# A change to a kernel

A Trainium2 kernel in Tile. Each change is traced through the code before it is run; then its result is given, and at the end why.

## The inputs

From the reference program:

~~~python
D_MODEL = 1024
BATCH = 1
SEQ = 1024
DEPTH = 2
DEC_BATCH = 1
DEC_SEQ = 32
PAST_LEN = 128
CHUNK = 64
N_A = DEPTH // 2
N_B = DEPTH - N_A
D_MIX = D_MODEL
CONV_W = 3
N_HEADS = 16
HEAD_DIM = D_MODEL // N_HEADS
D_ATT = N_HEADS * HEAD_DIM
D_FF = 2816
Q_BLOCK = 128
EPS = 1e-6
kernel_name = "yoco_shortconv_fox_convffn_step"
_drawn_inputs = setup_inputs
def setup_inputs(seed: int = 0) -> dict:
    key = jax.random.key(seed)
    ks = jax.random.split(key, 24)
    f32 = jnp.float32
    nrm = lambda k, shape, s: jax.random.normal(k, shape, f32) * s
    gain = lambda k, shape: 1.0 + 0.01 * jax.random.normal(k, shape, f32)
    w_kv = nrm(ks[9], (D_MODEL, 2 * D_ATT + N_HEADS), D_MODEL ** -0.5)
    w_kv = w_kv.at[:, 2 * D_ATT:].multiply(0.1)
    return {
        "x_prompt": nrm(ks[0], (BATCH, SEQ, D_MODEL), 1.0),
        "x_sample": nrm(ks[1], (DEC_BATCH, DEC_SEQ, D_MODEL), 1.0),
        "state_conv_a": nrm(ks[2], (N_A, DEC_BATCH, CONV_W - 1, D_MIX), 1.0),
        "state_ffn_conv": nrm(ks[3], (DEPTH, DEC_BATCH, CONV_W - 1, 2 * D_FF), 1.0),
        "cache_k": nrm(ks[4], (DEC_BATCH, PAST_LEN, N_HEADS, HEAD_DIM), 1.0),
        "cache_v": nrm(ks[5], (DEC_BATCH, PAST_LEN, N_HEADS, HEAD_DIM), 1.0),
        "cache_logf": jax.nn.log_sigmoid(4.0 + 0.1 * jax.random.normal(ks[6], (DEC_BATCH, PAST_LEN, N_HEADS), f32)),
        "a_norm": gain(ks[7], (N_A, D_MODEL)),
        "w_a_in": nrm(ks[8], (N_A, D_MODEL, 3 * D_MIX), D_MODEL ** -0.5),
        "a_conv_w": nrm(ks[10], (N_A, CONV_W, D_MIX), CONV_W ** -0.5),
        "w_a_out": nrm(ks[11], (N_A, D_MIX, D_MODEL), D_MIX ** -0.5),
        "kv_norm": gain(ks[12], (D_MODEL,)),
        "w_kv": w_kv,
        "b_f": 4.0 + 0.1 * jax.random.normal(ks[13], (N_HEADS,), f32),
        "b_norm": gain(ks[14], (N_B, D_MODEL)),
        "w_q": nrm(ks[15], (N_B, D_MODEL, D_ATT), D_MODEL ** -0.5),
        "w_o": nrm(ks[16], (N_B, D_ATT, D_MODEL), D_ATT ** -0.5),
        "ffn_norm": gain(ks[17], (DEPTH, D_MODEL)),
        "w_ffn_up": nrm(ks[18], (DEPTH, D_MODEL, 2 * D_FF), D_MODEL ** -0.5),
        "ffn_conv_w": nrm(ks[19], (DEPTH, CONV_W, 2 * D_FF), CONV_W ** -0.5),
        "w_ffn_down": nrm(ks[20], (DEPTH, D_FF, D_MODEL), D_FF ** -0.5),
        "final_norm": gain(ks[21], (D_MODEL,)),
    }
def setup_inputs(seed=0):
    import zlib
    import numpy as np
    out = dict(_drawn_inputs(seed))
    spreads = {}
    factors = {'cache_logf': 200.0,
     'a_norm': 3.829,
     'kv_norm': 157.76,
     'b_norm': 200.0,
     'ffn_norm': 26.765,
     'final_norm': 163.425,
     'cache_k': 29.063,
     'cache_v': 37.474}
    for name, (base, spread) in spreads.items():
        noise = np.random.default_rng([zlib.crc32(name.encode()), seed]).standard_normal(out[name].shape)
        drawn = base * np.exp(spread * noise) if base else spread * noise
        out[name] = __import__('jax').numpy.asarray(drawn.astype(out[name].dtype))
    for name, factor in factors.items():
        out[name] = (out[name] * factor).astype(out[name].dtype)
    return out
~~~

## The kernel

This version passes the check below. Parts that the changes do not touch are left out, as marked.

~~~python
from contextlib import ExitStack, contextmanager
from itertools import zip_longest
import numpy as np
import concourse.bass as bass
import concourse.bacc as bacc
import concourse.tile as tile
from concourse import mybir
from concourse.bass_utils import run_bass_kernel_spmd
from concourse.masks import make_identity
F32 = mybir.dt.float32
BF = mybir.dt.bfloat16
F32R = mybir.dt.float32r
AF = mybir.ActivationFunctionType
OP = mybir.AluOpType
D = 1024
SEQ = 1024
DEC = 32
PAST = 128
HEADS = 16
HD = 64
DFF = 2816
EPS = 1e-6
TT = SEQ + DEC
S0 = SEQ
PAD = 2
TC = TT + PAD
CA = ((0, 384), (384, 768), (768, TT))
LO, HI = slice(0, 64), slice(64, 128)
HALF = ((LO, HI), (HI, LO))
CH = ((0, 352), (352, 704), (704, TT))
HALVES = ((0, TT // 2), (TT // 2, TT))
HB = TT // 2
QB = HB // 2
SIDE = TT // 12
WID = TT + 2 * PAD
ENDS = tuple((i, i + TT // 4) for i in range(0, TT, TT // 4))
NK = D // 128
NF = DFF // 128
NP = HEADS // 2
SLOTS = 20
UPSLOTS = 14
NEG = -3.0e38
ORDER = (0, 2, 1, 3)
BANKS = dict(d=(3, 512), s=(2, 1024), o=(1, 512))
UPBANKS = dict(d=(2, 512), p=(3, 1024))
WIDE = ''.join(t * n for t, (n, _) in BANKS.items())
AHEAD = 30
MATMULS = 6
def spread(c, before, less=0):
    cut = [(max(c[0], a), min(c[1], b), i) for i, (a, b) in enumerate(((0, SEQ), (SEQ, TT)), 1)]
    if not before:
        return [(slice(*c), slice(*c))]
    return [(slice(a, b), slice(a + i * before - less, b + i * before - less)) for a, b, i in cut if a < b]
class InOrder:
    def __init__(self, tc, engine):
        self.tc, self.engine = tc, engine
    def __getattr__(self, name):
        f = getattr(self.engine, name)
        return lambda *a, **k: self.tc.keep_in_program_order(f(*a, **k))
class Strict:
    def __init__(self, tc, nc):
        self.nc = nc
        self.tensor, self.vector, self.scalar = (InOrder(tc, e) for e in (nc.tensor, nc.vector, nc.scalar))
    def __getattr__(self, name):
        return getattr(self.nc, name)
class Net:
    def __init__(self, ctx, tc, a):
        self.tc, self.nc, self.a = tc, tc.nc, a
        self.xp = ctx.enter_context(tc.tile_pool(name="xp", bufs=3 * NK))
        self.wp = ctx.enter_context(tc.tile_pool(name="wp", bufs=4))
        self.cp = ctx.enter_context(tc.tile_pool(name="cp", bufs=1))
        self.sm = ctx.enter_context(tc.tile_pool(name="sm", bufs=2))
        self.dr = ctx.enter_context(tc.tile_pool(name="dr", bufs=1, space=bass.MemoryType.DRAM))
        self.wide = True
        self.turn = 0
        self.xd = [[self.dr.tile([128, HB], F32, name=f"xd{m}{i}") for i in range(2)] for m in range(NK)]
        self.last = []
# ... lines 78 to 80 left out
    def strict(self):
        nc, self.nc = self.nc, Strict(self.tc, self.nc)
        yield
        self.nc = nc
    def at(self, steps, fn):
        self.due.setdefault(self.step + steps, []).append(fn)
    def job(self, fn, cost=0.5, wait=0, label=None):
        self.jobs.append((self.step + wait, cost, fn, label))
    def until(self, label):
        while label and any(j[3] == label for j in self.jobs):
            self.jobs.pop(0)[2]()
    def tick(self, room=1.0):
        self.step += 1
        for fn in self.due.pop(self.step, ()):
            fn()
        while self.jobs and room > 0 and self.jobs[0][0] <= self.step:
            _, cost, fn, _ = self.jobs.pop(0)
            fn()
            room -= cost
    def finish(self):
        while self.due:
            self.tick(0)
        for _, _, fn, _ in self.jobs:
            fn()
        self.jobs = []
    def keep(self, name, shape=None, dt=F32):
        return self.xp.tile(shape or [128, TT], dt, name=name, tag="x")
    def slot(self, name, shape=None, dt=F32, tag="slot", bufs=None):
        return self.ph.tile(shape or [128, TT], dt, name=name, tag=tag, **({"bufs": bufs} if bufs else {}))
    def temp(self, name):
        return self.slot(name, None, F32, *self.temps)
    @contextmanager
    def phase(self, bufs, temps=("slot", None), banks=BANKS):
        self.temps, self.banks, self.rtag = temps, banks, ("slot", None) if temps[0] == "slot" else ("rs", 1)
        with (self.tc.tile_pool(name="ph", bufs=bufs) as self.ph,
              self.tc.tile_pool(name="ps", bufs=1, space=bass.MemoryType.PSUM) as self.ps):
            yield
    def spilled(self, m):
        return zip(self.xd[m], (slice(*c) for c in HALVES))
    def spill(self, x, m):
        for d, cs in self.spilled(m):
            self.nc.sync.dma_start(d, x[m][:, cs])
    def load(self, x, m):
        x[m] = self.keep(f"x{m}")
        for d, cs in self.spilled(m):
            self.nc.sync.dma_start(x[m][:, cs], d)
    def bank(self, tag):
        n, w = self.banks[tag]
        return self.ps.tile([128, w], F32, name="pb_" + tag, tag=tag, bufs=n)
    def dbank(self):
        if not self.wide or self.banks is UPBANKS:
            return self.bank("d")
        tag = WIDE[self.turn % len(WIDE)]
        self.turn += 1
        return self.bank(tag)
    def spare(self):
        return "o" if "o" in self.banks else "d"
    def singles(self, but=()):
        tags = [(t, w) for t, (n, w) in self.banks.items() if t not in but for _ in range(n)]
        while True:
            for tag, w in tags[-1:] + tags[:-1]:
                t = self.bank(tag)
                for i in range(0, w, 512):
                    yield t[:, i:i + 512]
    def const(self, name, src, shape):
        t = self.cp.tile(shape, F32, name=name)
        self.nc.sync.dma_start(t, src)
        return t
    def consts(self):
        nc, a = self.nc, self.a
        self.gain = self.const("gain", a["gains"], [128, 6, NK])
        self.kq = self.cp.tile([128, 2, NK], F32, name="kq")
        nc.vector.tensor_copy(self.kq[:, 0], self.gain[:, 2])
        nc.vector.tensor_scalar(self.kq[:, 1], self.gain[:, 3], HD ** -0.5, None, op0=OP.mult)
        self.ident = self.cp.tile([128, 128], F32, name="ident")
        make_identity(nc, self.ident)
        self.ones = self.cp.tile([128, 128], F32, name="ones")
        nc.vector.memset(self.ones, 1.0)
        self.epst = self.cp.tile([128, 1], F32, name="epst")
        nc.vector.memset(self.epst, EPS)
    def staged(self, src, raw=None):
        nc = self.nc
        raw = raw or self.wp.tile([128, NK, 128], F32, name="wraw", bufs=1)
        nc.sync.dma_start(raw, src.rearrange("p (k c) -> p k c", c=128))
        h, l = (self.wp.tile([128, NK, 128], F32R, name=n, tag="w") for n in ("wh", "wl"))
        self.ready.append((h, l))
        yield
        self.nc.scalar.activation(h, raw, AF.Copy)
        yield
        self.nc.vector.tensor_sub(l, raw, h.bitcast(F32))
        yield
    def weights(self, src, gain=None, keep=False, cuts=((0, 8),)):
        nc = self.nc
        raw = self.wp.tile([128, NK, 128], F32, name="wraw", bufs=1)
        src = src.rearrange("p (k c) -> p k c", c=128)
# ... lines 176 to 182 left out
        h, l = (self.keep(n, [128, NK, 128], F32R) if keep else self.wp.tile([128, NK, 128], F32R, name=n, tag="w")
# ... lines 184 to 187 left out
        return h, l
    def split(self, src, name, gain=None, keep=True, cuts=((slice(0, TT), slice(0, TT)),)):
        nc = self.nc
        h, l = ((self.keep if keep else self.slot)(name + i, dt=F32R) for i in "hl")
        for d, p in cuts:
            if gain is None:
                self.high = nc.scalar.activation(h[:, d], src[:, p], AF.Copy)
                nc.vector.tensor_sub(l[:, d], src[:, p], h[:, d].bitcast(F32))
            else:
                self.high = nc.scalar.activation(h[:, d], src[:, p], AF.Copy, scale=gain)
                nc.vector.scalar_tensor_tensor(l[:, d], src[:, p], gain, h[:, d].bitcast(F32),
                                               op0=OP.mult, op1=OP.subtract)
        return h, l
    def chain(self, ps, w, xs, c, ks=None):
        nc = self.nc
        n = len(xs)
        for i in ks or range(n):
            (xh, xl), (wh, wl) = xs[i], w[i]
            nc.tensor.matmul(ps, wh, xh[:, c[0]:c[1]], start=(i == 0), stop=False)
            nc.tensor.matmul(ps, wh, xl[:, c[0]:c[1]], start=False, stop=False)
            nc.tensor.matmul(ps, wl, xh[:, c[0]:c[1]], start=False, stop=(i == n - 1))
    def start(self, acc, fresh):
        self.acc, self.fresh, self.raws, self.rs = acc, fresh, [], None
    def outer(self, w, xs, cuts):
        ps = [self.dbank()[:, :c[1] - c[0]] for c in cuts]
        for k in range(NK):
            for t, c in zip(ps, cuts):
                self.chain(t, w, xs, c, range(k, k + 1))
        return ps
    def unit(self, src, xs, dst, before=0):
        nc = self.nc
        h, l = self.ready.pop(0) if self.ready else self.weights(src)
# ... lines 220 to 234 left out
    def settle(self):
        for r, c in self.rstd(self.acc):
            for t, before in self.raws:
                for p, d in spread(c, before):
                    self.nc.vector.tensor_mul(t[:, d], t[:, d], r[:, p.start - c[0]:p.stop - c[0]])
    def square_add(self, x, acc, m, hurry=False):
        nc = self.nc
        n = x.shape[-1]
        if m == 0:
            nc.scalar.activation(acc, x, AF.Square)
            return lambda: None
        sq = self.temp("sq")[:, :n]
        nc.scalar.activation(sq, x, AF.Square)
        return lambda: (nc.vector if hurry or m == NK - 1 else nc.gpsimd).tensor_add(acc, acc, sq)
    def rstd(self, acc, cuts=CH):
        out = self.rs = self.slot("rstd", None, F32, *self.rtag)
        for c in cuts:
            for _ in self.rstd_steps(acc, out, c):
                pass
            yield out[:, slice(*c)], c
    def rstd_steps(self, acc, out, c, own=False):
        nc = self.nc
        cs, n = slice(*c), (c[1] - c[0]) // SIDE
        def bank():
            return self.bank(self.spare()) if own else self.dbank()
        ps = bank()[:SIDE, :n]
# ... lines 261 to 263 left out
        e, w, r = (self.sm.tile([SIDE, n], F32, name="n" + k, tag="n" + k, bufs=2) for k in "ewr")
        nc.scalar.activation(e, ps, AF.Sqrt, bias=self.epst[:SIDE], scale=1.0 / D)
# ... lines 266 to 274 left out
        yield
        ps = bank()[:, :c[1] - c[0]]
        nc.tensor.matmul(ps, self.ones[:SIDE], dg.rearrange("p n c -> p (n c)"), start=True, stop=True)
        nc.scalar.activation(out[:, cs], ps, AF.Copy)
        yield
    def diag(self, shape):
        return self.temp("dg")[:SIDE, :shape[1] * SIDE].rearrange("p (n c) -> p n c", c=SIDE)
    def tokenwise(self, weight, acts, x, scale, units=(), lag=False):
        g, hurry = len(acts), not units
        banks, wide = self.singles(self.spare()), self.singles()
        acc, out = self.keep("acc"), self.keep("rstd")
        def add(ps, m, c, cs):
            self.nc.vector.tensor_add(x[m][:, cs], x[m][:, cs], ps)
            self.at(1, self.square_add(x[m][:, cs], acc[:, cs], m, hurry or c is ENDS[-1]))
            if not hurry:
                i = c[0] // HB
                self.nc.sync.dma_start(self.xd[m][i][:, c[0] - i * HB:c[1] - i * HB], x[m][:, cs])
        self.b = {n: [None] * (NK // 2) for n in ("11", "12", "21", "22", "t1", "t2", "t3", "t4")}
        for c in ENDS:
            cs, n = slice(*c), c[1] - c[0]
            early = [next(wide)[:, :n] for _ in range(NK)] if lag and c is ENDS[0] else []
            for m, ps in enumerate(early):
                self.chain(ps, weight(m), acts, c, range(g - 1))
            if c is ENDS[-1]:
                for i, u in enumerate(units):
                    w = self.staged(u, self.keep("wr", [128, NK, 128]) if i else None)
                    next(w)
                    for k in range(2):
                        self.at(3 + 3 * i + k, lambda w=w: next(w))
                for m in range(2 if units else 0):
                    for k, f in enumerate(self.part(x, 0, m)):
                        self.at(NK - 2 + m + k, f)
            for m in range(NK):
                ps = early[m] if early else next(banks)[:, :n]
                self.chain(ps, weight(m), acts, c, range(g - 1, g) if early else None)
                self.tick()
                self.at(1, lambda ps=ps, m=m, c=c, cs=cs: add(ps, m, c, cs))
            steps = self.rstd_steps(acc, out, c, True)
            for k in range(3):
# ... lines 314 to 325 left out
    def part(self, x, i, m):
        n = "21"[m < NK // 2] + "12"[i]
        def high():
            src = x[m][:, slice(*HALVES[i])]
            t = self.b[n][m % (NK // 2)] = (self.slot if n == "12" else self.keep)("b", [128, 2, HB], F32R)
            self.nc.scalar.activation(t[:, 0], src, AF.Copy)
        def low():
            t = self.b[n][m % (NK // 2)]
            self.nc.vector.tensor_sub(t[:, 1], x[m][:, slice(*HALVES[i])], t[:, 0].bitcast(F32))
        return high, low
    def normalise(self, x, gain):
        def one(m, c, r):
            xc = x[m][:, slice(*c)]
            self.nc.vector.scalar_tensor_tensor(xc, xc, self.gain[:, gain, m:m + 1], r, op0=OP.mult, op1=OP.mult)
        def f(c, r):
            return [lambda m=m: one(m, c, r) for m in range(NK)]
        return f
    def result(self, x):
        per = 2
        def some(m, c, r):
            nc, cs, n = self.nc, slice(*c), c[1] - c[0]
            y = self.keep("y", [128, per, n])
            for i in range(per):
                gain = self.gain[:, 5, m + i:m + i + 1]
                if c is ENDS[-1] and m + per < NK:
                    nc.vector.scalar_tensor_tensor(y[:, i], x[m + i][:, cs], gain, r, op0=OP.mult, op1=OP.mult)
                else:
                    nc.scalar.activation(y[:, i], x[m + i][:, cs], AF.Copy, scale=gain)
                    nc.gpsimd.tensor_mul(y[:, i], y[:, i], r)
            nc.sync.dma_start(self.a["o_y"][m:m + per, :, cs].rearrange("m p c -> p m c"), y)
        def f(c, r):
            return [lambda m=m: some(m, c, r) for m in range(0, NK, per)]
        return f
    def resident(self, units):
        ws = [self.weights(u, keep=i > 1) for i, u in enumerate(units)]
        return lambda m: [tuple(t[:, m % 2 * 4 + k] for t in ws[m // 2]) for k in range(4)]
    def halo(self, u, st):
        v = bass.AP(tensor=u.tensor, offset=u.offset, ap=[u.ap[0], [SEQ + PAD, 2], [1, PAD]])
        self.nc.gpsimd.tensor_copy(v, st.rearrange("p (a b) -> p a b", b=2))
    def tail(self, dst, u):
        v = bass.AP(tensor=u.tensor, offset=u.offset + SEQ, ap=[u.ap[0], [PAD + DEC, 2], [1, PAD]])
        self.nc.gpsimd.tensor_copy(dst.rearrange("p (a b) -> p a b", b=2), v)
    def conv(self, u, w):
        y = self.tap(u, w)
        self.taps(y, u, w, 1)
        self.taps(y, u, w, 2)
        return y
    def tap(self, u, w):
        y = self.slot("y", [128, TC])
        self.nc.scalar.activation(y, u[:, 0:TC], AF.Copy, scale=w[:, 0:1])
        return y
    def taps(self, y, u, w, i):
        self.nc.vector.scalar_tensor_tensor(y, u[:, i:i + TC], w[:, i:i + 1], y, op0=OP.mult, op1=OP.add)
    def down(self, units, acts, x, done=None, lag=False):
        for _ in self.down_steps(units, acts, x, done, lag):
            pass
    def down_steps(self, units, acts, x, done=None, lag=False):
        nc, g = self.nc, len(acts)
        tiles, early = {}, {}
        banks = self.singles() if lag else iter(self.dbank, None)
        def wt(i):
            if i // 8 not in tiles:
                tiles[i // 8] = self.weights(units[i // 8])
            h, l = tiles[i // 8]
            return h[:, i % 8], l[:, i % 8]
        def some(m, c, ks=None):
            ps = early.setdefault((m, c), None)
            if ps is None:
                ps = early[m, c] = next(banks)[:, :c[1] - c[0]]
            self.chain(ps, [wt(m * g + k) for k in range(g)], acts, c, ks)
            return ps
# ... lines 397 to 399 left out
        for m in range(NK):
            for c in CH:
# ... lines 402 to 405 left out
                yield
    def normed(self, x, name, gain, first=False):
        acc = (self.slot if first else self.keep)("acc")
        parts = {}
        def f(m, c=(0, TT)):
            if self.late_square(x[m], acc, m, c):
                return
            parts[m] = self.split(x[m], name, None if gain is None else self.gain[:, gain, m:m + 1],
                                  cuts=[(slice(*c),) * 2 for c in (CH if first and m == 0 else ((0, TT),))])
            if c[0] == 0 or m < NK - 1:
                with self.tc.issue_after(self.high.ins):
                    self.square_add(x[m], acc, m)()
        return f, acc, parts
    def late_square(self, x, acc, m, c):
        if m == NK - 1 and c != (0, TT):
            self.square_add(x[:, c[0]:c[1]], acc[:, c[0]:c[1]], m)()
        return c[1] < TT
    def begin(self, x, early, late):
        k2, b = NK // 2, self.b
        us = [self.slot("u", [128, WID]) for _ in range(2)]
        one, two = (slice(*c) for c in HALVES)
        orders = tuple(range(NK)), tuple(k + i for k in range(k2) for i in (0, k2))
        def made(n, k, src):
            def high():
                near = n in ("t2", "t4") or n == "t3" and k < 2
                t = b[n][k] = (self.keep if near else self.slot)("b", [128, 2, HB], F32R)
                self.nc.scalar.activation(t[:, 0], src, AF.Copy)
            def low():
                t = b[n][k]
                self.nc.vector.tensor_sub(t[:, 1], src, t[:, 0].bitcast(F32))
            return high, low
        def first(k):
            p = x[k]
            self.nc.vector.tensor_sub(p[:, one], p[:, two], p[:, one])
        def second(k):
            p, q = x[k], x[k + k2]
            self.nc.vector.tensor_sub(p[:, two], q[:, two], p[:, two])
            self.nc.vector.tensor_sub(q[:, two], q[:, two], p[:, one])
        def third(k):
            q = x[k + k2]
            self.nc.vector.tensor_sub(q[:, one], q[:, two], q[:, one])
        t1 = [made("t1", k, x[k][:, one]) for k in range(k2)]
        t2 = [made("t2", k, x[k + k2][:, two]) for k in range(k2)]
        t3 = [made("t3", k, x[k][:, two]) for k in range(k2)]
        t4 = [made("t4", k, x[k + k2][:, one]) for k in range(k2)]
        for i in range(2):
            c = HALVES[i]
            ps = [self.bank("p").rearrange("p (q c) -> p q c", q=2) for _ in us]
            for n, m in enumerate(orders[i]):
                if i == 0:
                    for j in range(n + 2 if n == 0 else n + 3, min(n + 4, NK)):
                        for k, f in enumerate(self.part(x, 0, j)):
                            self.at(1 + k, f)
                    if n >= 5:
                        self.norms(x, orders[1][2 * n - 10:2 * n - 8])
                elif n < 1:
                    self.norms(x, orders[1][6:8])
                t = b["21"[m < k2] + "12"[i]][m % k2]
                for p, (h, l) in zip(ps, self.ready):
                    w = (h[:, m], l[:, m])
                    for q in range(2):
                        cq = slice(q * QB, (q + 1) * QB)
                        for z, (f, g) in enumerate(((0, 0), (0, 1), (1, 0))):
                            self.nc.tensor.matmul(p[:, q, :QB], w[f], t[:, g, cq], start=(n == 0 and z == 0),
                                                  stop=(n == NK - 1 and z == 2), skip_group_check=True)
                if i and n == 4 or not i and n == 0:
                    next(early)
                self.tick(0.4 if i == 0 or n < 2 else 0.7)
                if i and n % 2:
                    k = n // 2
                    self.job(lambda k=k: first(k), 0.7)
                    self.job(t1[k][0], 0)
                    if k:
                        self.job(t1[k - 1][1], 0.7)
            for u, p in zip(us, ps):
                if i == 0:
                    self.nc.scalar.activation(u[:, PAD:PAD + HB].rearrange("p (q c) -> p q c", q=2), p[:, :, :QB],
                                              AF.Copy)
                else:
                    for d, q, s in self.cuts():
                        self.nc.scalar.activation(u[:, d], p[:, q, s], AF.Copy)
        self.ready = []
        self.job(t1[-1][1], 0.7, label="t1")
        for k in range(k2 + 1):
            if k < k2:
                self.job(lambda k=k: second(k), 1.4)
                self.job(t2[k][0], 0)
            if k:
                self.job(t2[k - 1][1], 0.7, label="t2")
        order = (2, 3, 0, 1)
        for k, last in zip(order + (None,), (None,) + order):
            if k is not None:
                self.job(t3[k][0], 0)
            if last is not None:
                self.job(t3[last][1], 0.7, label="t3")
        for k in range(k2 + 1):
            if k < k2:
                self.job(lambda k=k: third(k), 0.7)
                self.job(t4[k][0], 0)
            if k:
                self.job(t4[k - 1][1], 0.7, label="t4")
        todo = late(us)
        for i in (0, 4, 1, 2, 3, 5, 6, 7):
            cost, f = todo[i]
            self.job(f, cost)
        return b, us
    def norms(self, x, ms):
        for m in ms:
            self.at(1, self.norm[m])
        for j, m in enumerate(ms):
            for k, f in enumerate(self.part(x, 1, m)):
                self.at(1 + j + k, f)
    def cuts(self):
        a, n = HB + PAD, SEQ - HB - QB
        return ((slice(a, a + QB), 0, slice(0, QB)), (slice(a + QB, a + QB + n), 1, slice(0, n)),
                (slice(WID - DEC, WID), 1, slice(n, QB)))
    def pipeline(self, n, group, make, down, done):
        acts, pend = [], None
        first = n % group
        groups = [list(range(first))] if first else []
        groups += [list(range(i, i + group)) for i in range(first, n, group)]
        for gi, g in enumerate(groups):
            mine = []
            for j, i in enumerate(g):
                mine.append(make(i))
                if j == 0 and pend and not (gi == len(groups) - 1):
                    down(*pend, None)
                    pend = None
# ... lines 534 to 537 left out
    def convs(self, state, taps, n):
        t = self.slot("cv", [128, 11, n], F32, "cv", 1)
        st, cw, out = (t[:, i:j].rearrange("p i n -> p (i n)").rearrange("p (n i) -> p n i", n=n)
                       for i, j in ((0, 4), (4, 7), (7, 11)))
        self.nc.sync.dma_start(st, state)
        self.nc.sync.dma_start(cw, taps)
        return st, cw, out
    def mixer(self, x, parts, after):
# ... lines 546 to 563 left out
        def down(gi, acts, after):
            units = a["w_out"][4 * gi:4 * gi + 4]
            if after:
                ws = self.resident(units)
                with self.strict():
                    self.tokenwise(ws, acts, x, after, self.first(0))
            else:
                self.down(units, acts, x)
        self.pipeline(NK, 4, make, down, after)
        nc.sync.dma_start(a["o_conv_a"], out)
    def block(self, src, i):
        t = self.slot("wr", [128, NK // 2, 128], F32, "wr", 5)
        self.nc.sync.dma_start(t, src.rearrange("p (k c) -> p k c", c=128)[:, i * 4:i * 4 + 4])
        return t
    def operand(self, src, keep=False):
        nc, shape = self.nc, [128, 2, NK // 2, 128]
        t = self.keep("wk", shape, F32R) if keep else self.wp.tile(shape, F32R, name="wb", tag="w")
        nc.scalar.activation(t[:, 0], src, AF.Copy)
        nc.vector.tensor_sub(t[:, 1], src, t[:, 0].bitcast(F32))
        return t
    def product(self, ps, w, b, begin=True, end=True):
        nc = self.nc
        for q in range(2):
            cs = slice(q * QB, (q + 1) * QB)
            for k, t in enumerate(b):
                for n, (i, j) in enumerate(((0, 0), (0, 1), (1, 0))):
                    nc.tensor.matmul(ps[:, q, :QB], w[:, i, k], t[:, j, cs], start=(begin and k == 0 and n == 0),
                                     stop=(end and k == len(b) - 1 and n == 2), skip_group_check=True)
    def pair(self, top, low, b, us, near=False, engine=None):
        u = (self.keep if near else self.slot)("u", [128, WID])
        v = self.slot("u", [128, WID])
        us += [u, v]
        mid = self.slot("mid", [128, HB], F32, "mid", 2)
        a11, a12, a21, a22 = self.block(top, 0), self.block(top, 1), self.block(low, 0), self.block(low, 1)
        s1, s2, s3 = (self.slot("ws", [128, NK // 2, 128], F32, "ws", 3) for _ in range(3))
        banks, ops = {}, {}
        def two(t):
            return t.rearrange("p (q c) -> p q c", q=2)
        m, c11, u3 = two(mid), two(u[:, PAD:PAD + HB]), two(v[:, PAD:PAD + HB])
        def operand(i, src, *sums):
            def add():
                for op, dst, x, y in sums:
                    getattr(engine or self.nc.gpsimd, "tensor_" + op)(dst, x, y)
            def split(keep=False):
                ops[i] = self.operand(src, keep)
            return add, split
        def product(i, bank, n, begin=True):
            def f():
                if begin:
                    banks[bank] = two(self.bank("p"))
                self.product(banks[bank], ops[i], b[n], begin=begin)
            return f
        def got(bank):
            return banks[bank][:, :, :QB]
        return (
            (*operand(0, a11), product(0, "p", "11"), lambda: self.nc.scalar.activation(m, got("p"), AF.Copy)),
            (*operand(1, s2, ("add", s1, a21, a22), ("sub", s2, s1, a11)), product(1, "q", "t2"),
             lambda: self.nc.vector.tensor_add(m, m, got("q"))),
            (*operand(2, a12), product(2, "p", "21", False), lambda: self.nc.scalar.activation(c11, got("p"), AF.Copy)),
            (*operand(3, s3, ("sub", s3, a11, a21)), product(3, "q", "t3"),
             lambda: self.nc.vector.tensor_add(u3, m, got("q"))),
            (*operand(4, s1), product(4, "r", "t1"), lambda: self.late(v, u3, got("r"))),
            (*operand(5, a22), product(5, "q", "t4"), lambda: self.nc.vector.tensor_sub(u3, u3, got("q"))),
            (*operand(6, s2, ("sub", s2, a12, s2)), product(6, "r", "22", False), lambda: self.late(u, m, got("r"))),
        )
    def first_pair(self, top, low, b, us):
        todo = self.pair(top, low, b, us, engine=self.nc.vector)
        later = todo[4][3]
        todo = [todo[i] for i in (0, 4, 2, 1, 3, 5, 6)]
        yield
        todo[3][0]()
        for _, operand, _, _ in todo[:2]:
            operand(True)
        todo[4][0]()
        yield
        for i, (_, _, product, evict) in enumerate(todo):
            self.until({1: "t1", 3: "t2", 4: "t3", 5: "t4"}.get(i))
            product()
            self.tick(1.4)
            if i + 2 < len(todo):
                if i + 3 == len(todo):
                    todo[-1][0]()
                todo[i + 2][1]()
            if i != 1:
                evict()
            if i == 4:
                later()
            yield
    def late(self, dst, src, ps):
        for d, q, s in self.cuts():
            self.nc.vector.tensor_add(dst[:, d], src[:, q, s], ps[:, q, s])
    def first(self, l):
        return [self.a["w_up"][l, i] for i in (0, NF)]
    def ffn(self, l, x, done):
        a, nc = self.a, self.nc
        later = []
        st, cw, out = self.convs(a["st_f"][l], a["cw_f"][l], 2 * NF)
        def act(t, g, v):
            y = {}
            def taps(i, u, t):
                self.halo(u, st[:, t])
                self.tail(out[:, t], u)
                y[i] = self.tap(u, cw[:, t])
            def last():
                self.nc.vector.tensor_mul(y[1], y[1], y[0])
                h = (self.slot if t % 2 else self.keep)("acth", dt=F32R)
                low = self.slot("actl", dt=F32R)
                for d, p in spread((0, TT), PAD, PAD):
                    self.nc.scalar.activation(h[:, d], y[1][:, p], AF.Copy)
                    self.nc.vector.tensor_sub(low[:, d], y[1][:, p], h[:, d].bitcast(F32))
                acts.append((h, low))
            todo = ((1.0, lambda: taps(0, g, t)),
                    (1.3, lambda: self.taps(y[0], g, cw[:, t], 1)),
                    (1.3, lambda: self.taps(y[0], g, cw[:, t], 2)),
                    (0.3, lambda: self.nc.scalar.activation(y[0], y[0], AF.Silu)),
                    (1.0, lambda: taps(1, v, NF + t)),
                    (1.3, lambda: self.taps(y[1], v, cw[:, NF + t], 1)),
                    (1.3, lambda: self.taps(y[1], v, cw[:, NF + t], 2)),
                    (2.5, last))
            return todo
        acts = []
        for t in range(1, NF):
            if t == 1:
                with self.strict():
                    early = self.first_pair(a["w_up"][l, 1], a["w_up"][l, NF + 1], self.b, later)
                    b, us = self.begin(x, early, lambda us: act(0, *us))
                    for _ in early:
                        pass
                self.finish()
                for _, f in act(1, *later):
                    f()
                fill, n, at, many, lag = iter(()), 0, 0, 4 * NK, 10
                continue
            if t % 2 == 0 and t < NF - 2:
                for _ in fill:
                    pass
                fill, acts, n, at = self.stream(a["w_down"][l, t - 2:t], acts), [], many, -lag
            us = []
            for todo in self.pair(a["w_up"][l, t], a["w_up"][l, NF + t], b, us, t == 2):
                for f in todo:
                    f()
                at += 1
                while n and (many - n) * (14 - lag) < at * many:
                    n -= 1
                    next(fill, None)
            for _, f in act(t, *us):
                f()
            if t % 2:
# ... lines 712 to 739 left out
    def masks(self):
        nc = self.nc
        jp = self.keep("jp", [128, 128], mybir.dt.int32)
        nc.gpsimd.iota(jp, pattern=[[1, 128]], base=0, channel_multiplier=-1)
        self.mask = self.slot("mask", [128, SEQ], BF, "mask", 1)
        nc.vector.memset(self.mask, 0.0)
        nc.vector.tensor_scalar(self.mask[:, SEQ - 128:], jp, 0.0, NEG, op0=OP.is_gt, op1=OP.mult)
# ... lines 747 to 749 left out
        raw = self.keep("wfr", [128, NK + 1, H])
        raw, bf = raw[:, :NK], raw[:, NK]
# ... lines 752 to 764 left out
        low = self.keep("zl", [H, TT])
# ... lines 766 to 775 left out
        ps = self.bank("s")[:, :nb * H].rearrange("p (b h) -> p b h", h=H)
# ... lines 777 to 802 left out
        for _ in range(3):
# ... lines 804 to 826 left out
        for src, dst, old in ((ek, self.kb, self.cb), (eq, self.qb, None)):
# ... lines 828 to 842 left out
    def scratch(self):
        self.kb, self.qb, self.cb, self.oh, self.ol = (
            self.dr.tile(shape, F32, name=n) for n, shape in (
                ("kbd", [HEADS, 4, TT]), ("qbd", [HEADS, 4, TT]), ("cbd", [HEADS, 4, PAST]),
                ("ohd", [NP, 128, TT]), ("old", [NP, 128, TT])))
    def put(self, dst, src, low=None):
        nc = self.nc
        hi = dst.rearrange("p b (x c) -> p b x c", c=64)[:, :, 0:4:3]
        lo = dst.rearrange("p b (x c) -> p b x c", c=64)[:, :, 1:3]
        v = src.rearrange("p b (x c) -> p b x c", c=64)
        nc.scalar.activation(hi, v, AF.Copy)
        (low or nc.vector).tensor_sub(lo, v, hi.bitcast(F32))
    def stacks(self, h):
        def new(name):
            return self.slot(name, None, F32R, "stk", 4) if h % 3 == 2 else self.keep(name, dt=F32R)
        return {"h": h, **{n: new(n) for n in ("ka", "kb", "qa", "qb")}}
    def fill(self, s, t, c):
        nc, cs, h = self.nc, slice(*c), s["h"]
# ... lines 861 to 863 left out
        low = nc.gpsimd if h else nc.vector
# ... lines 865 to 872 left out
    def rows(self, s):
        for n, src in (("kb", self.kb), ("qb", self.qb)):
            self.nc.sync.dma_start(s[n][64:68].bitcast(F32), src[s["h"]])
    def values(self, p, vp, v, c):
        nc = self.nc
        cs = slice(*c)
        nc.sync.dma_start(self.a["o_v"][p][:, cs], v)
        ps = self.bank("d")
# ... lines 881 to 892 left out
        raw = self.slot("craw", [128, 3, PAST], F32, "stage", 3)
# ... lines 894 to 903 left out
    def soften(self, blocks, rows):
        nc = self.nc
        nb = len(blocks)
        st = self.sm.tile([128, 6], F32, name="st", bufs=6)
        for i, (ps, m, prob) in enumerate(blocks):
# ... lines 909 to 911 left out
        for i, (ps, m, prob) in enumerate(blocks):
# ... lines 913 to 915 left out
        for i, (ps, m, prob) in enumerate(blocks):
# ... lines 917 to 936 left out
        order = self.order(s["h"])
# ... lines 938 to 944 left out
        def av(b, pt, n):
            for h in range(2):
                for kt in (2 * b, 2 * b + 1):
                    off = (kt - 2 * b) * 256
                    m = min(256, n - off)
                    nc.tensor.matmul(ob[:, 256 - m:], vt[:, kt], pt[:, h * 512 + off:h * 512 + off + m],
                                     start=(kt == 0 and h == 0), stop=(kt == 2 * j + 1 and h == 1),
                                     skip_group_check=True)
# ... lines 953 to 993 left out
    def sample(self, heads, s):
# ... lines 995 to 1007 left out
        ps = self.bank("d")
# ... lines 1009 to 1025 left out
        for i in range(2):
            self.join(heads[i]["h"], ob[:, i * DEC:(i + 1) * DEC], [S0], DEC)
    def order(self, h):
        return tuple(range(4)) if h == HEADS - 1 else ORDER
    def attend(self):
# ... lines 1031 to 1047 left out
        for cost in self.mix(*pend, self.acts[-1]):
            yield HEADS - 1, cost
    def gather(self, p, starts=None):
        nc = self.nc
        acts = [self.keep("act", dt=F32R) for _ in "hl"]
        for t, src in zip(acts, (self.oh, self.ol)):
            t = t.bitcast(F32)
            if starts is None:
                nc.sync.dma_start(t, src[p])
                continue
            nc.sync.dma_start(t[0:64], src[p][0:64])
            for cs in [slice(c, c + 256) for c in starts] + [slice(SEQ, TT)]:
                nc.sync.dma_start(t[64:128, cs], src[p][64:128, cs])
        return acts
    def weave(self, main, total, fillers):
        head, at, n = None, 0.0, 0
# ... lines 1064 to 1078 left out
    def attention(self, x, parts, after):
# ... lines 1080 to 1110 left out
        def keys(h):
            s = self.stacks(h)
            self.heads.append(s)
            s["v"] = self.vs[h // 2]
            yield from dense(a["w_kq"][h], (self.kq[:, 0], self.kq[:, 1]), lambda t, c: self.fill(s, t, c))
        def values(p):
            vp = self.vs[p] = self.slot("vp", [128, NK + 1, 256], F32R, "vp", 2)
            yield from dense(a["w_v"][p], (self.gain[:, 2],), lambda t, c: self.values(p, vp, t, c))
        def outs():
            with self.tc.issue_after(self.last[-3].ins):
                acts = [self.gather(p) for p in range(4)]
            for m in range(NK):
                with self.tc.issue_after(self.last[-1].ins):
                    self.load(x, m)
            self.acts = [self.gather(p) for p in range(4, 6)]
            yield from self.down_steps(a["w_o"][:4], acts, x)
        def mixed(h, vals, n):
            yield from keys(h)
            self.rows(self.heads[h])
            for _ in range(n):
                next(vals, None)
                yield
        half = {}
        def fillers(h):
            if h == HEADS - 1:
                return 3 * NK, outs()
            p = h // 2 + 1
            if p < NP and h % 2 == 0:
                half[p] = values(p)
            n = (4 if h % 2 else 8) if p < NP else 0
            return 12 + n, mixed(h + 1, half.get(p), n)
        def first():
            yield from values(0)
            yield from keys(0)
        for _ in zip_longest(first(), forget):
# ... lines 1146 to 1149 left out
        ws = self.resident(a["w_o"][4:])
# ... lines 1151 to 1165 left out
        f, acc, parts = net.normed(x, "x", 0, True)
# ... lines 1167 to 1171 left out
        f, acc, parts = net.normed(x, "x", None)
        def put_away(m, c):
            f(m, c)
            if c[1] == TT:
                net.spill(x, m)
# ... lines 1177 to 1182 left out
def cols(v):
    v = np.asarray(v)
    n = v.shape[-1] // 128
    return np.ascontiguousarray(np.moveaxis(v.reshape(v.shape[:-1] + (n, 128)), -1, 0))
def up_units(w):
    w = np.asarray(w)
    m = w.shape[1] // 128
    return np.ascontiguousarray(w.reshape(w.shape[0] // 128, 128, m, 128).transpose(2, 1, 0, 3)).reshape(m, 128, -1)
def down_units(w, sizes=(4, 4)):
    w = np.asarray(w)
    k = w.shape[0] // 128
    t = w.reshape(k, 128, w.shape[1] // 128, 128)
    out = []
    edges = np.cumsum((0,) + sizes)
    for i, j in zip(edges, edges[1:]):
        b = t[i:j].transpose(2, 0, 1, 3).reshape(-1, 128, 128)
        out.append(b.reshape(-1, 8, 128, 128).transpose(0, 2, 1, 3).reshape(-1, 128, 1024))
    return np.ascontiguousarray(np.concatenate(out))
def state(s):
    s = cols(s)
    return np.ascontiguousarray(np.concatenate([np.zeros_like(s), s], axis=1).transpose(0, 2, 1))
# ... lines 1204 to 1228 left out
OUTS = {
# ... lines 1230 to 1232 left out
def kernel(**inputs):
# ... lines 1234 to 1236 left out
    for n, v in ins.items():
        arrays[f"in_{n}"] = v
        args[n] = nc.dram_tensor(f"in_{n}", v.shape, mybir.dt.from_np(v.dtype), kind="ExternalInput").ap()
    for n, shape in OUTS.items():
        args[n] = nc.dram_tensor(f"out_{n}", shape, F32, kind="ExternalOutput").ap()
# ... lines 1242 to 1247 left out
    def tokens(v):
        t = v.reshape(-1, TT).T
        return c(t[:SEQ]), c(t[S0:])
    yp, ys = tokens(o["o_y"])
    kp, ks = tokens(o["o_k"])
# ... lines 1253 to 1262 left out
~~~

## The check

Each version is built for the chip and then run in the instruction-level simulator with its race detector on. The run must end, and the outputs must be finite and agree with the reference within bounds. A version can fail by a data race, a semaphore race, a deadlock, NaN or inf, wrong values, a read of memory that it has not written, or a refusal by the build. The simulator fills memory that was never written with NaN and refuses most reads of bytes that still belong to an earlier tile. Tile gives a tile its slot at its first write; tiles of one tag take their slots in the order in which the code first writes them, while other ready work may be reordered; a deadlock over slots is found when the kernel is built.

## Change 1, to the kernel above

~~~diff
--- before.py
+++ after.py
@@ -285,7 +285,7 @@
         acc, out = self.keep("acc"), self.keep("rstd")
         def add(ps, m, c, cs):
             self.nc.vector.tensor_add(x[m][:, cs], x[m][:, cs], ps)
-            self.at(1, self.square_add(x[m][:, cs], acc[:, cs], m, hurry or c is ENDS[-1]))
+            self.at(1, self.square_add(x[m][:, cs], acc[:, cs], m, hurry))
             if not hurry:
                 i = c[0] // HB
                 self.nc.sync.dma_start(self.xd[m][i][:, c[0] - i * HB:c[1] - i * HB], x[m][:, cs])
@@ -435,19 +435,13 @@
                 self.nc.vector.tensor_sub(t[:, 1], src, t[:, 0].bitcast(F32))
             return high, low
         def first(k):
-            p = x[k]
+            p, q = x[k], x[k + k2]
             self.nc.vector.tensor_sub(p[:, one], p[:, two], p[:, one])
+            self.nc.vector.tensor_sub(p[:, two], q[:, two], p[:, two])
         def second(k):
-            p, q = x[k], x[k + k2]
-            self.nc.vector.tensor_sub(p[:, two], q[:, two], p[:, two])
-            self.nc.vector.tensor_sub(q[:, two], q[:, two], p[:, one])
-        def third(k):
             q = x[k + k2]
+            self.nc.vector.tensor_sub(q[:, two], q[:, two], x[k][:, one])
             self.nc.vector.tensor_sub(q[:, one], q[:, two], q[:, one])
-        t1 = [made("t1", k, x[k][:, one]) for k in range(k2)]
-        t2 = [made("t2", k, x[k + k2][:, two]) for k in range(k2)]
-        t3 = [made("t3", k, x[k][:, two]) for k in range(k2)]
-        t4 = [made("t4", k, x[k + k2][:, one]) for k in range(k2)]
         for i in range(2):
             c = HALVES[i]
             ps = [self.bank("p").rearrange("p (q c) -> p q c", q=2) for _ in us]
@@ -470,13 +464,7 @@
                                                   stop=(n == NK - 1 and z == 2), skip_group_check=True)
                 if i and n == 4 or not i and n == 0:
                     next(early)
-                self.tick(0.4 if i == 0 or n < 2 else 0.7)
-                if i and n % 2:
-                    k = n // 2
-                    self.job(lambda k=k: first(k), 0.7)
-                    self.job(t1[k][0], 0)
-                    if k:
-                        self.job(t1[k - 1][1], 0.7)
+                self.tick(0.4)
             for u, p in zip(us, ps):
                 if i == 0:
                     self.nc.scalar.activation(u[:, PAD:PAD + HB].rearrange("p (q c) -> p q c", q=2), p[:, :, :QB],
@@ -485,28 +473,20 @@
                     for d, q, s in self.cuts():
                         self.nc.scalar.activation(u[:, d], p[:, q, s], AF.Copy)
         self.ready = []
-        self.job(t1[-1][1], 0.7, label="t1")
-        for k in range(k2 + 1):
-            if k < k2:
-                self.job(lambda k=k: second(k), 1.4)
-                self.job(t2[k][0], 0)
-            if k:
-                self.job(t2[k - 1][1], 0.7, label="t2")
-        order = (2, 3, 0, 1)
-        for k, last in zip(order + (None,), (None,) + order):
-            if k is not None:
-                self.job(t3[k][0], 0)
-            if last is not None:
-                self.job(t3[last][1], 0.7, label="t3")
-        for k in range(k2 + 1):
-            if k < k2:
-                self.job(lambda k=k: third(k), 0.7)
-                self.job(t4[k][0], 0)
-            if k:
-                self.job(t4[k - 1][1], 0.7, label="t4")
-        todo = late(us)
-        for i in (0, 4, 1, 2, 3, 5, 6, 7):
-            cost, f = todo[i]
+        sums = [(n, k, x[k + d][:, h]) for n, ks, d, h in (
+            ("t1", range(k2), 0, one), ("t3", (2, 3), 0, two), ("t2", range(k2), k2, two), ("t3", (0, 1), 0, two),
+            ("t4", range(k2), k2, one)) for k in ks]
+        for k in range(k2):
+            self.job(lambda k=k: first(k), 1.4)
+        for k in range(k2):
+            self.job(lambda k=k: second(k), 1.4)
+        todo = [made(*t) for t in sums]
+        for (high, _), (_, low) in zip(todo + [(None, None)], [(None, None)] + todo):
+            if high:
+                self.job(high, 0)
+            if low:
+                self.job(low, 0.7)
+        for cost, f in late(us):
             self.job(f, cost)
         return b, us
     def norms(self, x, ms):
@@ -589,7 +569,7 @@
                 for n, (i, j) in enumerate(((0, 0), (0, 1), (1, 0))):
                     nc.tensor.matmul(ps[:, q, :QB], w[:, i, k], t[:, j, cs], start=(begin and k == 0 and n == 0),
                                      stop=(end and k == len(b) - 1 and n == 2), skip_group_check=True)
-    def pair(self, top, low, b, us, near=False, engine=None):
+    def pair(self, top, low, b, us, near=False):
         u = (self.keep if near else self.slot)("u", [128, WID])
         v = self.slot("u", [128, WID])
         us += [u, v]
@@ -603,7 +583,7 @@
         def operand(i, src, *sums):
             def add():
                 for op, dst, x, y in sums:
-                    getattr(engine or self.nc.gpsimd, "tensor_" + op)(dst, x, y)
+                    getattr(self.nc.gpsimd, "tensor_" + op)(dst, x, y)
             def split(keep=False):
                 ops[i] = self.operand(src, keep)
             return add, split
@@ -626,29 +606,24 @@
             (*operand(5, a22), product(5, "q", "t4"), lambda: self.nc.vector.tensor_sub(u3, u3, got("q"))),
             (*operand(6, s2, ("sub", s2, a12, s2)), product(6, "r", "22", False), lambda: self.late(u, m, got("r"))),
         )
-    def first_pair(self, top, low, b, us):
-        todo = self.pair(top, low, b, us, engine=self.nc.vector)
-        later = todo[4][3]
-        todo = [todo[i] for i in (0, 4, 2, 1, 3, 5, 6)]
+    def plain(self, top, low, b, us):
+        us += [self.slot("u", [128, WID]) for _ in range(2)]
+        raw = [[self.block(src, i) for i in range(2)] for src in (top, low)]
         yield
-        todo[3][0]()
-        for _, operand, _, _ in todo[:2]:
-            operand(True)
-        todo[4][0]()
+        w = [[self.operand(t, True) for t in raw[0]]]
         yield
-        for i, (_, _, product, evict) in enumerate(todo):
-            self.until({1: "t1", 3: "t2", 4: "t3", 5: "t4"}.get(i))
-            product()
-            self.tick(1.4)
-            if i + 2 < len(todo):
-                if i + 3 == len(todo):
-                    todo[-1][0]()
-                todo[i + 2][1]()
-            if i != 1:
-                evict()
-            if i == 4:
-                later()
-            yield
+        for j, u in enumerate(us):
+            for i in (1, 0):
+                ps = self.bank("p").rearrange("p (q c) -> p q c", q=2)
+                for k in range(2):
+                    self.product(ps, w[j][k], b["12"[k] + "12"[i]], begin=k == 0, end=k == 1)
+                    self.tick(2.1)
+                    if len(w) < 2:
+                        w.append([self.operand(t) for t in raw[1]])
+                for d, q, s in self.cuts() if i else ((slice(PAD, PAD + QB), 0, slice(0, QB)),
+                                                      (slice(PAD + QB, PAD + HB), 1, slice(0, QB))):
+                    self.nc.scalar.activation(u[:, d], ps[:, q, s], AF.Copy)
+                yield
     def late(self, dst, src, ps):
         for d, q, s in self.cuts():
             self.nc.vector.tensor_add(dst[:, d], src[:, q, s], ps[:, q, s])
@@ -685,7 +660,7 @@
         for t in range(1, NF):
             if t == 1:
                 with self.strict():
-                    early = self.first_pair(a["w_up"][l, 1], a["w_up"][l, NF + 1], self.b, later)
+                    early = self.plain(a["w_up"][l, 1], a["w_up"][l, NF + 1], self.b, later)
                     b, us = self.begin(x, early, lambda us: act(0, *us))
                     for _ in early:
                         pass
~~~

### Trace

1. The hunks in order.
- `tokenwise.add`: the last quarter's `square_add` gets `hurry` only, so `acc` adds for m 1..6 move from vector to gpsimd.
- `begin`, sums: `first` now makes p_one and p_two, `second` makes q_two and q_one, and `third` goes. These work in place on `x` tiles.
- `begin`, loop: ticks are all 0.4, and no jobs are queued inside the loop.
- `begin`, after the loop: all firsts, all seconds, then the `t` splits in order t1, t3(2,3), t2, t3(0,1), t4 (tags "slot" and "x"), then `late(us)` in plain order.
- `pair`: `engine` is removed.
- `first_pair` becomes `plain`: four ordinary block products per output, using "wr", "x" (`wk`), "w" and PSUM "p".
- `ffn`: calls `plain`.

2. gpsimd add. `tensor_add(acc, acc, sq)` has all operands in SBUF (`keep` and `temp`), so it is legal there; the Trainium skill's PSUM page bars GpSimd only from PSUM. Could m=7 on vector overtake m=6 on gpsimd? Both access `acc[:, cs]`, so Tile orders them by read and write. The `sq` slot frees after the gpsimd add, which waits only on earlier work on `acc` and its own square. That is no cycle.

3. Algebra of the sums. Call the blocks B11 = x[k] one, B12 = x[k] two, B21 = x[k+4] one, B22 = x[k+4] two.
- Old: p_one = B12-B11, p_two = B22-B12, q_two = B22-p_one, q_one = q_two-B21.
- New `first`: p_one = B12-B11 reads p_two before p_two is overwritten by `tensor_sub(p[:, two], q[:, two], p[:, two])`, which reads the untouched B22.
- New `second`: `q[:, two] - x[k][:, one]` = B22-(B12-B11), then q_one = q_two-B21. The results are equal.
- `sums` sources: t1 is x[k] one, t3 x[k] two, t2 x[k+4] two, t4 x[k+4] one, as before. Names and indices cover k=0..3 for each, t3 as (2,3) and (0,1).

4. Are the raw splits taken before x is overwritten? `norms` is called at i=0 for n=5,6,7 and at i=1, n=0, with `at` delays up to 3. The last `part` low therefore runs by the third tick of i=1. The first in-place job is queued only after i=1, n=7. This is safe by emission order, and Tile tracks the tiles.

5. `plain` indexing. `part` names `"21"[m < 4] + "12"[i]`, so m<4 gives row "1". `plain` reads `b["12"[k] + "12"[i]]` with `w[j][k]` from `block(src, k)`, chunks 4k..4k+3. This pairs K half k with the same half of the weights. For j=0, i=1 the operands are "12" then "22"; for j=1, i=0 they are "11" then "21". `begin=k == 0, end=k == 1` sets start at k=0 in each q bank and stop at k=1. Each q lies in its own 512-float half of "p", so no other group's start clears its bits.

6. Evictions. With HB=528, QB=264, n=232, for i=1 the `cuts` fill 530:794, 794:1026 and 1028:1060. For i=0, 2:266 and 266:530 are filled. `halo` writes 0:2 and 1026:1028 before `tap`. Every column 0:1060 of u is written, so `tap` reads nothing unwritten. `later` is filled at the first `next(early)` by `us +=`, before `act(1, *later)`.

7. Generator stops. The first `next` (i=0, n=0) loads four blocks into "wr" (5 slots). The second (i=1, n=4) makes two `wk` tiles. The rest runs after `begin`. `w[1]` takes two "w" slots of four; `ready` held all four, but its last matmul is already emitted. That wait ends.

8. Jobs per tick in `plain`. Room is 2.1 and there are eight ticks. Firsts and seconds cost 1.4, so two run per tick, and the eight are gone after tick 4. Ticks 5..8 run three lows each (perhaps four by rounding), 12 to 16 of 18. So all of `late(us)` falls in `finish()`, after `plain` has ended.

9. Could "slot" deadlock under `Strict`? Long-lived tiles: `us` 2, "12" 4, `plain` u 2, t1 4, t3(2,3) 2, which makes 14, against UPSLOTS = 14 (the phase call itself is left out). The next would be `y` of act(0). "12" is now used until j=1, i=1, k=0, the fifth product. `y` is emitted only in `finish()`, after that product. Even t1 starts at tick 5, behind the last "12" matmul, so a shortage there would wait only on earlier work. No cycle.

10. Could tag "x" deadlock? There are 24 slots. Live after the loop: x 8, "11"/"21"/"22" 12, `wk` 2, which makes 22; tokenwise's `acc`, `rstd` and `wr` have had their last printed reads.
- t2(0), t2(1) take the two spare slots.
- t2(2) needs a third: x[2] is finished once t1(2) and t3(2) are split, and the order is t3(3) high, t3(2) low, t2(0) high, t3(3) low. So x[2] and x[3] are free for t2(2), t2(3).
- The `wk` slots, last read by product 4, leave room for t3(0), t3(1) too; their highs come at tick 7 or later.
- t4(0), t4(1) take x[0], x[1]: t3(1) low is emitted just before t4(1) high.
- t4(2) high follows t4(0) low, which frees x[4]; t4(3) high follows t4(1) low, which frees x[5].
Each wait points to work earlier in program order.

11. PSUM "p" has three buffers. Each `plain` bank is evicted on scalar before the next is taken, and the scalar work in front of an eviction waits only on earlier products. `begin`'s four banks are evicted before `plain` starts. No engine other than scalar reads these banks, and Tile orders it against the matmuls.

12. The rest. `until` has no callers left in the printed lines that depend on removed labels. Removing the mid-loop jobs leaves `tick(0.4)` for whatever `tokenwise` queued; that part is left out, but i=0 ticks are unchanged and `finish()` drains the remainder in order. `late(us)` yields (cost, f) pairs, run in listed order: `y[0]` is taken and passed to Silu before `last` multiplies. `acts` receives index 0 in `finish()`, then index 1. `pair` at t≥2 reads "11", "21", "22" and t1..t4, all present in `b`.

13. Weighing. No certain fault was found. The riskiest new access is the longer life of the "12" tiles beside t1, t3 and both u pairs; it closes because the jobs needing more slots are emitted after the fifth product. Next is tag "x", closed by the new order with t3(2,3) ahead of t2. The remaining doubt is hidden residents in either tag, which would show as a slot deadlock at build. The forecast is a pass.

Verdict before the run: it passes the check (chance of passing: 86 in 100).

### Result

The version passed the check.

## Why change 1 passed

A near version deadlocked:

~~~text
DeadlockException: Deadlock detected!
Tile wraw_11850 (needed by I-11851, InstDMACopy from kernel.py::177) is waiting for a slot of tag 'wraw' (without tag= or offset=, a tile's tag is its name) of pool 'wp' (bufs=1); all of that tag's slots are held by wraw_11746.
Tile b_3971 (needed by I-3972, InstActivation from kernel.py::59) is waiting for a slot of tag 'x' of pool 'xp' (bufs=24); all of that tag's slots are held by b_3408, b_3430, b_3501, b_3503, b_3528, b_3551, b_3570, b_3586, b_3620, b_3641, b_3666, b_3686, b_3935, b_3962, b_3965, b_3968, x0_99, x1_100, x2_101, x3_102, x4_103, x5_104, x6_105, x7_106.
[cut]
~~~

From that version to this one:

~~~diff
--- before.py
+++ after.py
@@ -474,6 +474,7 @@
                         self.nc.scalar.activation(u[:, d], p[:, q, s], AF.Copy)
         self.ready = []
-        sums = [(n, k, x[k + d][:, h]) for n, d, h in (("t1", 0, one), ("t2", k2, two), ("t3", 0, two), ("t4", k2, one))
-                for k in range(k2)]
+        sums = [(n, k, x[k + d][:, h]) for n, ks, d, h in (
+            ("t1", range(k2), 0, one), ("t3", (2, 3), 0, two), ("t2", range(k2), k2, two), ("t3", (0, 1), 0, two),
+            ("t4", range(k2), k2, one)) for k in ks]
         for k in range(k2):
             self.job(lambda k=k: first(k), 1.4)
@@ -612,6 +613,6 @@
         w = [[self.operand(t, True) for t in raw[0]]]
         yield
-        for i in (1, 0):
-            for j, u in enumerate(us):
+        for j, u in enumerate(us):
+            for i in (1, 0):
                 ps = self.bank("p").rearrange("p (q c) -> p q c", q=2)
                 for k in range(2):
~~~

The decisive rule comes from the check text, the code and the message: a tile needs a slot at its first write, `xp` has 24, and under `Strict` these scalar and vector instructions keep program order.

In the near version `sums` listed t1, t2, then all of t3. The held list is `x0` to `x7` plus 16 `b` tiles: twelve for "11", "21", "22" and t2(0..3), the next `b` tiles that `made` keeps, as `b_3935`, `b_3962`, `b_3965`, `b_3968`. Both `wk` slots are already reused. `b_3971` is then t3(0), at `kernel.py::59`. No `x` slot can come free: x[0..3] are still read by t3 splits that are this one or later, and x[4..7] by t4 splits later still; the 16 `b` tiles are all read by `pair` from t = 2 on. The `wraw` wait is likely a consequence.

In the passing version `("t3", (2, 3), 0, two)` precedes t2. Those two tiles go to `self.slot`, since `near` is false for k of 2 and 3, so x[2] and x[3] end their reads early. Six tiles, t2(0..3) and t3(0,1), then meet six slots: two spare, two `wk`, x[2], x[3]. x[0], x[1], x[4], x[5] serve t4, each freed by a `low` emitted earlier.

On a chip. No chip run of this version is shown, and a pass in the simulator leaves that open.

The trace in hindsight. Step 10 decided it: t3(2) and t3(3) free x[2] and x[3] ahead of t2(2) and t2(3), which is the order that separates the near version. The other hunk, the swapped loops, moves the last read of the `wk` tiles from product 6 to product 4; alone it would leave t3(0) without a slot, since both `wk` slots were already reused.

Step 8 is false in "12 to 16 of 18": `sums` has 4+2+4+2+4 = 16 splits, so 16 lows. Four fit per tick, since 2.1 less three times 0.7 leaves a positive remainder in floats; the near message's ids agree. Its end holds, as the last low leaves the room negative and `late(us)` waits for `finish()`. Step 11 is too narrow in "waits only on earlier products": from tick 5 the scalar splits in front of an eviction also wait on vector sums and lows, all emitted earlier, so its conclusion stands.

Step 9 used the left-out `phase` call for `UPSLOTS`; step 12 left the queue from `tokenwise` open. The pass settles the doubt about hidden residents, since a slot deadlock is found when the kernel is built.

To carry over. When splits are reordered in a strictly ordered stream over a full tile tag, check for each new tile that some holder's last reader is emitted before the tile's first write.
